# A change to a kernel

A Trainium2 kernel in raw Bass. Each change is traced through the code before it is run; then its result is given, and at the end why.

## The inputs

From the reference program:

~~~python
D_MODEL = 1024
BATCH = 1
SEQ = 512
DEPTH = 1
HEAD_DIM = 64
N_HEADS = D_MODEL // HEAD_DIM
H_A = N_HEADS // 2
H_B = N_HEADS - H_A
G_B = 2
R_B = H_B // G_B
BLK_A = 256
TOPK_A = 3
QC_A = 32
CMP_LEN = 32
CMP_STRIDE = 16
CMP_HIDDEN = 256
SEL_BLK = 64
SEL_TOPK = 16
WINDOW = 512
QC_B = 64
N_BUCKETS = 32
MAX_DIST = 128
FFN_HIDDEN = ((8 * D_MODEL // 3 + 255) // 256) * 256
ADA_CHUNKS = 6
PAD_MULT = 256
W_IN_COLS = 3 * H_A * HEAD_DIM + H_B * HEAD_DIM + 6 * G_B * HEAD_DIM + 3 * H_B
NEG = -1e30
BIG = 1e9
EPS = 1e-6
kernel_name = 'hymba_moba_nsa_t5bias_adaln_swiglu'
_drawn_inputs = setup_inputs
def setup_inputs(seed: int = 0) -> dict:
    key = jax.random.key(seed)
    ks = jax.random.split(key, 24)
    L, D, DH = DEPTH, D_MODEL, HEAD_DIM
    def nrm(k, shape, s):
        return jax.random.normal(k, shape, jnp.float32) * s
    def gain(k, shape):
        return 1.0 + 0.05 * jax.random.normal(k, shape, jnp.float32)
    return {
        'x': nrm(ks[0], (BATCH, SEQ, D), 1.0),
        'c': nrm(ks[1], (BATCH, D), 1.0),
        'rel_bias': nrm(ks[2], (N_BUCKETS, N_HEADS), 0.5),
        'w_ada': nrm(ks[3], (L, D, ADA_CHUNKS * D), 0.5 * D ** -0.5),
        'b_ada': nrm(ks[4], (L, ADA_CHUNKS * D), 0.01),
        'g_mix': gain(ks[5], (L, D)),
        'w_in': nrm(ks[6], (L, D, W_IN_COLS), D ** -0.5),
        'q_norm_a': gain(ks[7], (L, DH)),
        'k_norm_a': gain(ks[8], (L, DH)),
        'q_norm_b': gain(ks[9], (L, DH)),
        'k_norm_cmp': gain(ks[10], (L, DH)),
        'k_norm_sel': gain(ks[11], (L, DH)),
        'k_norm_win': gain(ks[12], (L, DH)),
        'cmp_pe_k': nrm(ks[13], (L, CMP_LEN, DH), 0.5),
        'cmp_w1_k': nrm(ks[14], (L, CMP_LEN * DH, CMP_HIDDEN), (CMP_LEN * DH) ** -0.5),
        'cmp_w2_k': nrm(ks[15], (L, CMP_HIDDEN, DH), CMP_HIDDEN ** -0.5),
        'cmp_pe_v': nrm(ks[16], (L, CMP_LEN, DH), 0.5),
        'cmp_w1_v': nrm(ks[17], (L, CMP_LEN * DH, CMP_HIDDEN), (CMP_LEN * DH) ** -0.5),
        'cmp_w2_v': nrm(ks[18], (L, CMP_HIDDEN, DH), CMP_HIDDEN ** -0.5),
        'w_out': nrm(ks[19], (L, D, D), D ** -0.5),
        'g_ffn': gain(ks[20], (L, D)),
        'w_gu': nrm(ks[21], (L, D, 2 * FFN_HIDDEN), D ** -0.5),
        'w_down': nrm(ks[22], (L, FFN_HIDDEN, D), FFN_HIDDEN ** -0.5),
    }
def setup_inputs(seed=0):
    import zlib
    import numpy as np
    out = dict(_drawn_inputs(seed))
    spreads = {}
    factors = {'rel_bias': 3.057,
     'b_ada': 5.937,
     'g_mix': 8.0,
     'q_norm_a': 8.0,
     'k_norm_a': 8.0,
     'q_norm_b': 8.0,
     'k_norm_cmp': 8.0,
     'k_norm_sel': 8.0,
     'k_norm_win': 8.0,
     'cmp_pe_k': 8.0,
     'cmp_w1_k': 3.113,
     'cmp_w2_k': 2.994,
     'g_ffn': 3.941}
    for name, (base, spread) in spreads.items():
        noise = np.random.default_rng([zlib.crc32(name.encode()), seed]).standard_normal(out[name].shape)
        drawn = base * np.exp(spread * noise) if base else spread * noise
        out[name] = __import__('jax').numpy.asarray(drawn.astype(out[name].dtype))
    for name, factor in factors.items():
        out[name] = (out[name] * factor).astype(out[name].dtype)
    return out
~~~

## The kernel

This version passes the check below. Parts that the changes do not touch are left out, as marked.

~~~python
import math
from contextlib import ExitStack
import numpy as np
import concourse.bass as bass
from concourse import mybir
F32 = mybir.dt.float32
F32R = mybir.dt.float32r
ALU = mybir.AluOpType
ACT = mybir.ActivationFunctionType
AXX = mybir.AxisListType.X
P = 128
SEQ, D = 512, 1024
T = SEQ // P
KD = D // P
DH = 64
FFN = 2816
NF = FFN // P
# ... lines 18 to 26 left out
W_OUT, W_GU, W_DN = 22, 30, 30 + 2 * NF
N_W = W_DN + NF
N_EARLY = 16
C_C, C_BM, C_GM, C_GF, C_BF, C_GAIN, C_PE = 0, 8, 24, 32, 40, 64, 70
N_COLS = C_PE + 2 * CL // 2
G_QB, G_KSL, G_KWN, G_QA, G_KA, G_KCMP = range(6)
# ... lines 33 to 38 left out
def layer(nc, wst, ada_e, ada_l, xd, cols, shc, oneh, rel, brow, wgl, w1, w2, out):
    bvd = nc.dram_tensor("bias_by_distance", (16, BV), F32, kind="Internal").ap()
    x_v = xd.rearrange("b (t p) d -> p (b t) d", p=P)
    out_v = out.rearrange("b (t p) d -> p (b t) d", p=P)
    with ExitStack() as top:
        def sb(name, shape, dt=F32, ctx=top):
            return ctx.enter_context(nc.sbuf_tensor(name, shape, dt))
        def sem(name):
            return top.enter_context(nc.semaphore(name))
        ps = [top.enter_context(nc.psum_tensor(f"ps{i}", [P, 512], F32)) for i in range(8)]
        par = sb("par", [P, N_COLS])
        shp = sb("shp", [P, 388])
# ... lines 51 to 57 stand in the diff
        am = sb("am", [P, KD])
        modf = sb("modf", [P, 3 * KD])
        modfb = sb("modfb", [P, 3 * KD])
        af = sb("af", [P, KD])
        gq = sb("gq", [P, 2])
        gtm = sb("gtm", [P, D])
# ... lines 64 to 68 left out
        mhi, mlo = hp[:, 0:KD, :], hp[:, KD:2 * KD, :]
        h1hi, h1lo = mhi, mlo
# ... lines 71 to 79 left out
        with ExitStack() as c:
            x0 = sb("x0", [P, T, D], F32, c)
            xn = sb("xn", [P, T, D], F32, c)
# ... lines 83 to 85 left out
        mf = sb("mf", [P, 8, SEQ], F32, ca)
# ... lines 87 to 89 left out
        with ExitStack() as c:
# ... lines 91 to 113 left out
            with ExitStack() as c2:
                hf = sb("hf", [P, 2, SEQ], F32, c2)
# ... lines 116 to 123 left out
        with ExitStack() as c:
            QK = sb("QK", [P, 2, 3, SEQ], F32R, c)
            L = sb("L", [P, 2, LW], F32, c)
            bias = sb("bias", [P, 2, SEQ], F32, c)
# ... lines 128 to 134 left out
        x1 = sb("x1", [P, T, D])
        ob = sb("ob", [P, 2, 512])
        hf2 = sb("hf2", [P, 2, SEQ])
        with ExitStack() as c:
            xn2 = sb("xn2", [P, T, D], F32, c)
        with ExitStack() as c:
            sil = sb("sil", [P, 2, SEQ], F32, c)
            actf = sb("actf", [P, 2, SEQ], F32, c)
            ahi, alo = (sb(n, [P, NF, SEQ], F32R, c) for n in ("ahi", "alo"))
        with ExitStack() as c:
            yT = sb("yT", [P, KD, SEQ], F32, c)
            yo = sb("yo", [P, T, D], F32, c)
        s_par, s_shp, s_x, s_rel, s_gl, s_w2, s_w1, s_brow = map(
            sem, "par_in shp_in x_in rel_in gl_in w2_in w1_in brow_in".split())
        s_raw = [sem(f"raw{i}_in") for i in range(4)]
        s_r2 = [sem(f"ring2_{i}_in") for i in range(4)]
        s_eps, s_silc, s_xss, s_xst, s_xrs, s_xn = map(
            sem, "eps_set silc_done xss_done xst_done xrs_done xn_done".split())
# ... lines 153 to 158 stand in the diff
        s_kvE, s_kst, s_Rz, s_R = map(sem, "kvT_evac kst_in R_zero R_built".split())
        s_pj, s_ev, s_ssr, s_std, s_nrm = map(
            sem, "proj_psum proj_evac ss_done std_done nat_normed".split())
        s_ach = sem("acc_added")
        s_hid, s_gelu, s_kcp, s_kce, s_kcr, s_kcst, s_kcn, s_kctp, s_kcT = map(
            sem, "hid_psum gelu_done kc_psum kc_evac kc_ss kc_std kc_normed kcT_psum kcT_evac".split())
        s_glT, s_gltp = map(sem, "glT_evac gates_psum".split())
        s_glh, s_gll, s_glp, s_sig, s_gq = map(sem, "gl_hi gl_lo gl_psum gates_done gq_done".split())
        s_csc, s_cm, s_cex, s_cpt, s_cpte, s_pvc, s_mixc = map(
            sem, "cs_psum cm_done c_exp pcT_psum pcT_evac pvc_psum mixc_done".split())
        s_tp, s_tpev, s_vz, s_kcz = map(sem, "tp_psum tp_evac vbd_zero kcT_zero".split())
        s_dch, s_begun = map(sem, "dve_chain begun".split())
        s_stg = [sem(f"staged{a}") for a in range(2)]
        s_S, s_L, s_E, s_rch, s_rg, s_P, s_T, s_Phi, s_Plo, s_PV = map(
            sem, "S_psum logits exp_done rec_done rg_done P_scaled PT_psum PT_hi PT_lo PV_psum".split())
        s_kn = sem("nsa_k_staged")
# ... lines 175 to 180 stand in the diff
            sem, "silu_done prod_done a_hi a_lo dn_psum yT_done y_psum yo_done out_done".split())
        s_h2tp, s_hf2, s_h2hi, s_xn2, s_x2ss, s_x2st, s_modf = map(
            sem, "h2_psum hf2_done h2_hi xn2_done x2_ss x2_std modf_done".split())
        block = top.enter_context(nc.Block())
        TP = ([("q", 4 + i) for i in range(4)] + [("gtm", 0), ("kb", 4), ("kb", 5), ("gtm", 1), ("col", 2)]
# ... lines 186 to 188 left out
        N_A = 4
        SLOT = [(w % 4) for w in range(N_W)]
        def raw_count(w):
            return 16 * (N_EARLY // 4 + w // 4 + 1)
        @block.sync
# ... lines 194 to 204 stand in the diff
            sp.dma_start(brow_s, brow).then_inc(s_brow, 16)
            sp.dma_start(glr[:, :, :], wgl).then_inc(s_gl, 16)
            sp.dma_start(w2s[:, :, :, :], w2).then_inc(s_w2, 16)
# ... lines 208 to 214 left out
                else:
                    sp.wait_ge(s_lo, w - 3)
                sp.dma_start(raw[:, SLOT[w], :], wst[w]).then_inc(s_raw[SLOT[w]], 16)
# ... lines 218 to 224 stand in the diff
                    sp.dma_start(w1s[:, :, :], w1[1]).then_inc(s_w1, 16)
                if 4 <= w < 20:
                    late(2 * (w - 4))
                    late(2 * (w - 4) + 1)
            for w in range(W_OUT, W_OUT + 4):
                weights(w)
            top_, low_ = slice(0, 64), slice(64, 128)
            def move(dst, src, done):
                sp.dma_start(dst.bitcast(F32), src.bitcast(F32)).then_inc(done, 16)
            def stage_bias(a, qi):
                sp.dma_start(bias[:, a, :], bass.AP(bvd.tensor, qi * (2 * BV) + a * BV, [[1, P], [1, SEQ]])
                             ).then_inc(s_stg[a], 16)
            def stage(u, a):
                h = slice(64 * a, 64 * a + 64)
# ... lines 239 to 245 left out
            def stage_nsa(r, a):
                h = slice(64 * a, 64 * a + 64)
# ... lines 248 to 279 left out
            sp.dma_start(x1[:, :, :], x_v).then_inc(s_x1in, 16)
            for w in range(W_OUT + 4, W_GU):
# ... lines 282 to 295 left out
        def _(pool):
            nc.gpsimd.memset(eps[:, :], EPS).then_inc(s_eps, 1)
            nc.gpsimd.memset(R[:, :, :, :, :], 0.0).then_inc(s_Rz, 1)
            nc.gpsimd.memset(Vbd[:, :, :, :], 0.0).then_inc(s_vz, 1)
            nc.gpsimd.memset(kcT[:, :, :], 0.0).then_inc(s_kcz, 1)
            def low(w, slot):
# ... lines 302 to 307 stand in the diff
            pool.wait_ge(s_Rz, 1)
            pool.wait_ge(s_par, 16)
            for kv in range(2):
                for g in range(2):
                    win = view(Kst[:, kv, g, :], [[1, CL // 2], [CS // 2, NCMP]])
                    pe_ = view(par[:, C_PE + 16 * kv:C_PE + 16 * kv + 16], [[1, CL // 2], [0, NCMP]])
                    nc.gpsimd.tensor_tensor(R[:, kv, :, g, 0:NCMP], win, pe_, ALU.add).then_inc(s_R, 1)
            for w in range(W_KV, W_OUT + 4):
                low(w, SLOT[w])
            def low_part(n, src, j, hi, lo):
                pool.wait_ge(s_qkh, n + 1)
                pool.sem_inc(s_begun)
                nc.gpsimd.tensor_tensor(hp[:, lo, :], src[:, bass.ds(j, 1), :].rearrange("p o n -> p (o n)"),
                                        hp[:, hi, :].bitcast(F32), ALU.subtract).then_inc(s_qkl, 1)
# ... lines 322 to 329 left out
            def scale(H, a):
                pool.wait_ge(s_rg, H + 1)
                for t in range(T):
                    l_ = L[:, a, L_AT[t]:L_AT[t] + P * (t + 1)]
                    nc.gpsimd.tensor_tensor(l_, l_, view(rg[:, a, t:t + 1], [[0, P * (t + 1)]]), ALU.mult
                                            ).then_inc(s_P, 1)
            def v_low(H, a, V, col):
                pool.wait_ge(s_vh, H + 1)
                pool.sem_inc(s_begun)
                nc.gpsimd.tensor_tensor(VS[:, a, :, DH:2 * DH], V[:, :, bass.ds(col, DH)],
                                        VS[:, a, :, 0:DH].bitcast(F32), ALU.subtract).then_inc(s_vl, 1)
# ... lines 341 to 366 left out
            with pool.Fori(0, (N_W - W_OUT - 4) // 4) as i:
                for r in range(4):
                    low(4 * i + (W_OUT + 4 + r), SLOT[W_OUT + 4 + r])
            for w in range(W_OUT + 4 + (N_W - W_OUT - 4) // 4 * 4, N_W):
                low(w, SLOT[w])
        @block.scalar
        def _(act):
            act.wait_ge(s_par, 16)
            nc.scalar.activation(silc[:, :], par[:, C_C:C_C + KD], ACT.Silu).then_inc(s_silc, 1)
            act.wait_ge(s_x, 16)
            for t in range(T):
                nc.scalar.activation(xn[:, t, :], x0[:, t, :], ACT.Square,
                                     accum_out=xss[:, t:t + 1]).then_inc(s_xss, 1)
            act.wait_ge(s_eps, 1)
            act.wait_ge(s_xss, T)
            nc.scalar.activation(xst[:, :], xss[:, 0:T], ACT.Sqrt, bias=eps[:, :], scale=1.0 / D).then_inc(s_xst, 1)
            act.wait_ge(s_xrs, 1)
            for t in range(T):
                nc.scalar.activation(xn[:, t, :], x0[:, t, :], ACT.Copy, scale=xrs[:, t:t + 1]).then_inc(s_xn, 1)
            act.wait_ge(s_bvp, 1)
            nc.scalar.activation(bvs[:, 0:512], ps[6][0:16, 0:512], ACT.Copy).then_inc(s_bvs, 1)
            nc.scalar.activation(bvs[:, 512:BV], ps[7][0:16, 0:BV - 512], ACT.Copy).then_inc(s_bvs, 1)
# ... lines 389 to 391 left out
            def h_chunk(kk, hbuf, a_col, s_col, tp, hfs, lo_s, n_lo, banks):
                act.wait_ge(tp, kk + 1)
                if kk >= 2:
# ... lines 395 to 403 stand in the diff
            def high_w(w):
# ... lines 405 to 417 stand in the diff
            act.wait_ge(s_kvE, 2)
            for g in range(2):
# ... lines 420 to 422 left out
            high_w(5)
# ... lines 424 to 428 left out
            def square(q, src, width):
                if q >= 2:
                    act.wait_ge(s_ssr, q - 1)
                return nc.scalar.activation(sq[:, q % 2, 0:width], src, ACT.Square)
            def normed_block(blk, b, width, v_dst):
                if b >= 2:
                    act.wait_ge(s_tp, {2: 4, 3: 7}[b])
                for t in range(T):
                    evac(blk, t)
                    nc.scalar.activation(nat[:, b % 2, t, 0:width], ps[t][:, 0:width], ACT.Copy)
                    if v_dst is not None:
                        nc.scalar.activation(v_dst[:, t, :], ps[t][:, width:512], ACT.Copy)
# ... lines 441 to 443 left out
                nc.scalar.activation(stb[:, b, 0:T * h], ssb[:, b, 0:T * h], ACT.Sqrt, bias=eps[:, :],
                                     scale=1.0 / DH).then_inc(s_std, 1)
# ... lines 446 to 483 left out
            nc.scalar.activation(kcq[:, :, :], kc_ps, ACT.Square).then_inc(s_kce, 1)
# ... lines 485 to 489 left out
            nc.scalar.activation(glT[:, :], ps[6][0:24, :], ACT.Copy).then_inc(s_glT, 1)
# ... lines 491 to 501 left out
            for g in range(2):
                h = slice(64 * g, 64 * g + 64)
                nc.scalar.activation(kcT[h, g, :], ps[7][h, 256:288], ACT.Copy,
                                     scale=par[h, C_GAIN + G_KCMP:C_GAIN + G_KCMP + 1]).then_inc(s_kcT, 1)
# ... lines 506 to 517 left out
            for w in (22, 23, 24):
                high_w(w)
            for t in range(T):
                evac(4, t)
                nc.scalar.activation(VA[:, t, :], ps[t][:, :], ACT.Copy).then_inc(s_ev, 1)
            high_w(25)
            for n in range(16, len(TP)):
                evac_tp(n)
            for p in range(4):
                act.wait_ge(s_mct, p + 1)
                nc.scalar.activation(mf[:, 4 + p, :], ps[4 + p][:, :], ACT.Copy).then_inc(s_mcte, 1)
            def high_part(src, j, hi):
                nc.scalar.activation(hp[:, hi, :], src[:, bass.ds(j, 1), :].rearrange("p o n -> p (o n)"), ACT.Copy
# ... lines 531 to 544 left out
            def v_high(a, V, col):
                nc.scalar.activation(VS[:, a, :, 0:DH], V[:, :, bass.ds(col, DH)], ACT.Copy).then_inc(s_vh, 1)
            def exp(H, a, tiles):
                for t in tiles:
                    act.wait_ge(s_L, 4 * H + (t + 1))
                    l_ = L[:, a, L_AT[t]:L_AT[t] + P * (t + 1)]
# ... lines 551 to 556 stand in the diff
                o_ = slice(64 - 64 * a, 128 - 64 * a)
                nc.scalar.activation(tmp[64 * a:64 * a + 64, :], ps[6 + a][o_, :], ACT.Copy).then_inc(s_tmp, 1)
            def half(H, a, v_next, prev=None, scores=True):
                act.wait_ge(s_PV, H + 1)
                for t in range(T):
                    act.wait_ge(s_T, 4 * H + (t + 1))
                    nc.scalar.activation(PThi[:, 0:t + 1, P * t:P * t + P],
                                         ps[4 + t % 2][:, 0:P * (t + 1)].rearrange("p (j q) -> p j q", q=P),
                                         ACT.Copy).then_inc(s_Phi, 1)
# ... lines 566 to 594 left out
                        q_high_nsa(i + 1, STGN * i + (STG * N_A + STGN))
                    half(4 * i + (2 * N_A + 2 * br + 1), 1, (VB, 128 - 128 * br), prev=2 * i + 2 * N_A if br else None)
            for br in range(2):
# ... lines 598 to 619 stand in the diff
                        w0 = W_GU + 4 + 2 * jj + r
                        act.wait_ge(s_mm, 4 * i + (w0 - 3))
                        high(None, SLOT[w0], 16 * i + raw_count(w0))
                    act.wait_ge(s_mm, 4 * i + (W_GU + 2 * jj + 2))
                    act.wait_ge(s_prod, 2 * i + (jj + 1))
# ... lines 625 to 630 left out
            for w in range(W_DN + 20, N_W):
                high_w(w)
            for dt in range(KD):
                if dt % 2:
                    act.wait_ge(s_dn, dt + 1)
                    nc.scalar.activation(yT[:, dt, :], ps[dt][:, :], ACT.Copy, scale=modfb[:, 16 + dt:17 + dt]
                                         ).then_inc(s_yT, 1)
        @block.vector
        def _(dve):
            chain = [0]
            def link(ins):
                chain[0] += 1
                ins.then_inc(s_dch, 1)
                dve.wait_ge(s_dch, chain[0])
            dve.wait_ge(s_par, 16)
            nc.vector.tensor_scalar(gq[:, 0:1], par[:, C_GAIN + G_QB:C_GAIN + G_QB + 1], SCALE, None, ALU.mult)
            nc.vector.tensor_scalar(gq[:, 1:2], par[:, C_GAIN + G_QA:C_GAIN + G_QA + 1], SCALE, None, ALU.mult
                                    ).then_inc(s_gq, 1)
            def split(kk, hbuf, hi_t, lo_t, hfs, his, los):
                dve.wait_ge(hfs, kk + 1)
                nc.vector.tensor_copy(hi_t[:, kk, :], hbuf[:, kk % 2, :]).then_inc(his, 1)
                dve.wait_ge(his, kk + 1)
                nc.vector.tensor_tensor(lo_t[:, kk, :], hbuf[:, kk % 2, :], hi_t[:, kk, :].bitcast(F32),
                                        ALU.subtract).then_inc(los, 1)
            echain = [0]
            def early(e):
# ... lines 657 to 659 left out
                for c in range(2):
                    w_ = raw[:, e % 4, 512 * c:512 * c + 512]
                    s_ = silc[:, 2 * cp + c:2 * cp + c + 1]
                    if cp == 0 and c == 0:
                        i = nc.vector.tensor_scalar(a_, w_, s_, None, ALU.mult)
                    else:
                        dve.wait_ge(s_each, echain[0])
                        i = nc.vector.scalar_tensor_tensor(a_, w_, s_, a_, ALU.mult, ALU.add)
                    echain[0] += 1
                    i.then_inc(s_each, 1)
            def modulation(hf_):
                dve.wait_ge(s_adamm, hf_ + 1)
                k4 = slice(4 * hf_, 4 * hf_ + 4)
                link(nc.vector.tensor_tensor(modm[:, k4, :], ps[6 + hf_][:, 0:8].rearrange("p (k g) -> p k g", g=2),
                                             par[:, C_BM + 8 * hf_:C_BM + 8 * hf_ + 8]
                                             .rearrange("p (k g) -> p k g", g=2), ALU.add))
                nc.vector.scalar_tensor_tensor(am[:, k4], modm[:, k4, 0:1].rearrange("p k o -> p (k o)"), 1.0,
                                               par[:, C_GM + 4 * hf_:C_GM + 4 * hf_ + 4], ALU.add, ALU.mult
                                               ).then_inc(s_mod, 1)
# ... lines 679 to 682 left out
            nc.vector.reciprocal(xrs[:, :], xst[:, :]).then_inc(s_xrs, 1)
            for e in range(2, 9):
                early(e)
# ... lines 686 to 696 stand in the diff
            achain = [0]
            def late(k):
                j, cp = divmod(k, 4)
                dve.wait_ge(s_r2[k % 4], 16 * (k // 4 + 1))
                a_ = acc[j]
                for c in range(2):
                    w_ = ring2[:, k % 4, 512 * c:512 * c + 512]
                    s_ = silc[:, 2 * cp + c:2 * cp + c + 1]
                    if cp == 0 and c == 0:
                        i = nc.vector.tensor_scalar(a_, w_, s_, None, ALU.mult)
                    else:
                        dve.wait_ge(s_ach, achain[0])
                        i = nc.vector.scalar_tensor_tensor(a_, w_, s_, a_, ALU.mult, ALU.add)
                    achain[0] += 1
                    i.then_inc(s_ach, 1)
            def norm_block(b, h):
                for t in range(T):
                    q = 4 * b + t
                    dve.wait_ge(s_ev, {0: 0, 1: 4, 2: 8, 3: 12}[b] + t + 1)
                    nc.vector.tensor_reduce(ssb[:, b, t * h:t * h + h],
                                            sq[:, q % 2, 0:64 * h].rearrange("p (h d) -> p h d", d=DH), AXX, ALU.add
                                            ).then_inc(s_ssr, 1)
                dve.wait_ge(s_std, b + 1)
                link(nc.vector.reciprocal(rsb[:, b, 0:T * h], stb[:, b, 0:T * h]))
                v = nat[:, b % 2, :, 0:64 * h].rearrange("p t (h d) -> p t h d", d=DH)
                nc.vector.tensor_tensor(v, v, view(rsb[:, b, 0:1], [[h, T], [1, h], [0, DH]]), ALU.mult
# ... lines 723 to 731 left out
            nc.vector.tensor_reduce(kcs[:, 0, :], kcq[:, :, :], AXX, ALU.add).then_inc(s_kcr, 1)
# ... lines 733 to 751 left out
            nc.vector.tensor_tensor(cm[:, :, :], cm[:, :, :], view(cst[:, 0, 0:1], [[1, 32], [0, NC]]),
                                    ALU.subtract).then_inc(s_cm, 1)
# ... lines 754 to 756 left out
            link(nc.vector.tensor_tensor(cst[:, 3, :].rearrange("p (a q t) -> p a q t", a=2, t=T),
                                         cst[:, 2, :].rearrange("p (a q t) -> p a q t", a=2, t=T),
                                         view(gv[:, 0:1, 0:1], [[T, 2], [2 * T, 4], [1, T]]), ALU.mult))
# ... lines 760 to 765 left out
            for p in range(4):
                dve.wait_ge(s_pvc, p + 1)
                nc.vector.tensor_tensor(
                    mixc[:, :, 128 * p:128 * p + 128].rearrange("p t (a d) -> p a t d", a=2),
                    ps[p][:, :].rearrange("p (a t d) -> p a t d", a=2, t=T),
                    view(cst[:, 3, 4 * p:4 * p + 1], [[16, 2], [1, T], [0, DH]]), ALU.mult).then_inc(s_mixc, 1)
            def logits(H, a, staged, tiles=range(T), first=False):
                dve.wait_ge(s_stg[a], staged)
                for t in tiles:
                    w = P * (t + 1)
                    dve.wait_ge(s_S, 4 * H + (t + 1))
                    if not first:
                        dve.wait_ge(s_T, 4 * H + (t - 7))
                    dve.sem_inc(s_begun)
                    b_ = bias[:, a, 0:w][:, ::-1]
                    nc.vector.tensor_tensor_reduce(out=L[:, a, L_AT[t]:L_AT[t] + w], in0=ps[t][:, 0:w], in1=b_,
                                                   scale=-1.0, scalar=3e38, op0=ALU.add, op1=ALU.min,
                                                   accum_out=nmx[:, 4 * a + t:4 * a + t + 1]).then_inc(s_L, 1)
            def factors(H, a, gate):
                dve.wait_ge(s_E, 4 * H + 4)
                dve.sem_inc(s_begun)
                if isinstance(gate, str):
                    nc.vector.reciprocal(rg[:, a, :], sums[:, 4 * a:4 * a + 4]).then_inc(s_rg, 1)
                else:
                    nc.vector.reciprocal(rec[:, a, :], sums[:, 4 * a:4 * a + 4]).then_inc(s_rch, 1)
                    dve.wait_ge(s_rch, H - (2 * N_A - 1))
# ... lines 792 to 797 stand in the diff
                dve.wait_ge(s_tmp, out + 1)
                dve.wait_ge(s_PV, H + 2)
                dve.sem_inc(s_begun)
                if onto:
                    nc.vector.tensor_tensor(m, ps[6 + a][h, :], m, ALU.add).then_inc(s_own, 1)
                    dve.wait_ge(s_own, out - (2 * N_A - 2))
                    nc.vector.tensor_tensor(m, tmp[h, :], m, ALU.add).then_inc(s_cb, 1)
                else:
                    nc.vector.tensor_tensor(m, ps[6 + a][h, :], tmp[h, :], ALU.add).then_inc(s_cb, 1)
            def half(H, a, gate, staged=None, prev=None):
                for t in range(T):
                    dve.wait_ge(s_Phi, 4 * H + (t + 1))
                    hi = PThi[:, 0:t + 1, P * t:P * t + P].bitcast(F32)
                    nc.vector.tensor_tensor(PTlo[:, 0:t + 1, P * t:P * t + P],
                                            ps[4 + t % 2][:, 0:P * (t + 1)].rearrange("p (j q) -> p j q", q=P),
                                            hi, ALU.subtract).then_inc(s_Plo, 1)
# ... lines 814 to 822 left out
            nc.vector.memset(mf[64:128, N_A - 1, :], 0.0).then_inc(s_mfz, 1)
            nc.vector.memset(nmx[:, :], 0.0).then_inc(s_cb, 2)
            nc.vector.memset(rec[:, :, :], 0.0).then_inc(s_Plo, 2)
            nc.vector.memset(rg[:, :, :], 0.0).then_inc(s_PV, 1)
            dve.wait_ge(s_cb, 2)
# ... lines 828 to 831 left out
            logits(0, 0, STG, first=True)
            logits(1, 1, STG, first=True)
# ... lines 834 to 845 left out
            for br in range(2):
                for a in range(2):
# ... lines 848 to 863 stand in the diff
                    c_ = slice(512 * h, 512 * h + 512)
                    if t < T - 1:
                        dve.wait_ge(s_op, 3 * h + t + 1)
                    else:
                        dve.wait_ge(s_mm, W_OUT + 4 * h + 4)
                    if q >= 2:
                        dve.wait_ge(s_x1, q - 1)
                    nc.vector.tensor_tensor(ob[:, q % 2, :], ps[4 + t][:, :], gtm[:, c_], ALU.mult
# ... lines 872 to 881 stand in the diff
            nc.vector.memset(actf[:, 0, 0:1], 0.0).then_inc(s_alo, 2)
            with dve.Fori(0, NF // 2) as i:
                for jj in range(2):
                    dve.wait_ge(s_sil, 2 * i + (jj + 1))
                    dve.wait_ge(s_alo, 2 * i + (jj + 1))
                    nc.vector.tensor_tensor(actf[:, jj, :], ps[2 * jj + 1][:, :], sil[:, jj, :], ALU.mult
                                            ).then_inc(s_prod, 1)
                    dve.wait_ge(s_prod, 2 * i + (jj + 3))
# ... lines 890 to 892 left out
                    nc.vector.tensor_tensor(alo[:, bass.ds(2 * i + jj, 1), :].rearrange("p o n -> p (o n)"),
                                            actf[:, jj, :], a_.bitcast(F32), ALU.subtract).then_inc(s_alo, 1)
            for dt in range(KD):
                if dt % 2 == 0:
                    dve.wait_ge(s_dn, dt + 1)
                    nc.vector.tensor_scalar(yT[:, dt, :], ps[dt][:, :], modfb[:, 16 + dt:17 + dt], None, ALU.mult
                                            ).then_inc(s_nrm, 1)
            for t in range(T):
                for h in range(2):
                    dve.wait_ge(s_ytp, 2 * t + h + 1)
                    nc.vector.tensor_tensor(yo[:, t, 512 * h:512 * h + 512], ps[2 * t + h][:, :],
                                            x1[:, t, 512 * h:512 * h + 512], ALU.add).then_inc(s_yo, 1)
        @block.tensor
        def _(pe):
# ... lines 907 to 914 left out
            def x_chunk(kk):
                if kk >= 4:
                    pe.wait_ge(s_hf, kk - 3)
                for t in range(T):
                    mm = nc.tensor.transpose(ps[kk % 4][:, P * t:P * t + P], xn[:, t, P * kk:P * kk + P], ident)
                mm.then_inc(s_htp, 1)
# ... lines 921 to 923 left out
            for hf_ in range(2):
# ... lines 925 to 931 left out
                if hf_ == 0:
                    for kk in range(4, KD):
# ... lines 934 to 940 stand in the diff
                        kk = 4 * w + k4
                        for i, (s, m) in enumerate(PASSES):
                            mm = nc.tensor.matmul(ps[4 + kv][:, :],
                                                  W2[s][:, SLOT[w], 256 * k4 + P * kv:256 * k4 + P * kv + P],
# ... lines 945 to 947 left out
            def natural(w0, blk, acts, banks, out_sem, ev=None, split=None):
                for r in range(4):
                    pe.wait_ge(s_lo, w0 + r + 1)
                    if split is not None:
                        pe.wait_ge(split, 2 * r + 2)
                    for t in range(T):
                        if r == 0 and ev is not None:
                            ev(t)
                        for k2 in range(2):
                            kk = 2 * r + k2
                            for i, (s, m) in enumerate(PASSES):
                                mm = nc.tensor.matmul(banks[t][:, :], acts[s][:, kk, P * t:P * t + P],
                                                      W2[m][:, SLOT[w0 + r], 512 * k2:512 * k2 + 512],
                                                      start=(kk == 0 and i == 0), stop=(kk == KD - 1 and i == 2))
                        if r == 3 and t < T - 1:
                            mm.then_inc(out_sem, 1)
                    mm.then_inc(s_mm, 1)
# ... lines 965 to 1078 left out
            def scores(H, a, staged, tiles=range(T), first=False, br=None):
                pe.wait_ge(s_stg[a], staged)
                for t in tiles:
# ... lines 1082 to 1087 left out
                    nc.tensor.matmul(ps[t][:, 0:w], q_, k_[1], start=False, stop=True).then_inc(s_S, 1)
            def half(H, a, staged=None, br=None, start=True, stop=True, done=0):
# ... lines 1090 to 1100 left out
                if start:
                    pe.wait_ge(s_cb, done + 1)
# ... lines 1103 to 1109 left out
            scores(0, 0, STG, first=True)
# ... lines 1111 to 1125 left out
                         start=br == 0, stop=br == 1, done=2 * N_A + 6 + a)
            M1 = (mhi, mlo)
            for h in range(2):
                def ev(t, h=h):
# ... lines 1130 to 1150 stand in the diff
                                for q, (s, m) in enumerate(PASSES):
                                    c = 256 * k4 + P * gu
                                    mm = nc.tensor.matmul(ps[2 * jj + gu][:, :], W2[s][:, SLOT[w0], c:c + P],
                                                          M1[m][:, kk, :], start=(kk == 0 and q == 0),
                                                          stop=(kk == KD - 1 and q == 2))
# ... lines 1156 to 1162 stand in the diff
                                              start=(first and q == 0), stop=(last and q == 2))
                    if last:
# ... lines 1165 to 1172 stand in the diff
                    down(4 * i + (W_DN + 2 + r), SLOT[W_DN + 2 + r], 4 * i + (2 + r), False, False)
            for k in range(2 + (NF - 6) // 4 * 4, NF):
                down(W_DN + k, SLOT[W_DN + k], k, False, k == NF - 1)
            pe.wait_ge(s_yT, KD // 2)
            pe.wait_ge(s_nrm, 4 + KD // 2)
            for t in range(T):
                for h in range(2):
                    for q in range(4):
                        dt = 4 * h + q
                        mm = nc.tensor.transpose(ps[2 * t + h][:, P * q:P * q + P], yT[:, dt, P * t:P * t + P], ident)
# ... lines 1183 to 1262 left out
~~~

## The check

Each version is built for the chip and then run in the instruction-level simulator with its race detector on. The run must end, and the outputs must be finite and agree with the reference within bounds. A version can fail by a data race, a semaphore race, a deadlock, NaN or inf, wrong values, a read of memory that it has not written, or a refusal by the build. The simulator fills memory that was never written with NaN and refuses most reads of bytes that still belong to an earlier tile.

## Change 1, to the kernel above

~~~diff
--- before.py
+++ after.py
@@ -51,7 +51,8 @@
         ident, ones = shp[:, S_ID:S_ID + P], shp[:, S_ONE:S_ONE + P]
         eps = sb("eps", [P, 1])
         silc = sb("silc", [P, KD])
-        xss = sb("xss", [P, 2 * T])
+        xss = sb("xss", [P, T])
+        xss2 = sb("xss2", [P, 3 * T])
         xst = sb("xst", [P, T])
         xrs = sb("xrs", [P, T])
         modm = sb("modm", [P, KD, 2])
@@ -153,6 +154,7 @@
         s_bvp, s_bvs, s_bvd = map(
             sem, "bv_psum bv_sbuf bv_dram".split())
         s_each = sem("early_acc_added")
+        s_hlo2 = sem("h_lo_4_to_7")
         s_adamm, s_mod, s_htp, s_hf, s_hhi, s_hlo = map(
             sem, "ada_mm mod_done hT_psum hf_done h_hi h_lo".split())
         s_hi, s_lo, s_mm = map(sem, "w_hi w_lo w_used".split())
@@ -175,6 +177,7 @@
         s_qkh, s_qkl, s_vh, s_vl, s_tmp, s_own, s_cb, s_mct, s_mcte = map(
             sem, "qk_hi qk_lo v_hi v_lo out_moved own_added heads_done mixcT_psum mixcT_evac".split())
         s_mfz = sem("mf_zero")
+        s_x2s = sem("x2_sums")
         s_mhi, s_mlo, s_op, s_ot, s_x1, s_x1in, s_x1sq, s_h2lo = map(
             sem, "m_hi m_lo out_psum out_gated x1_done x1_in x1_sq h2_lo".split())
         s_sil, s_prod, s_ahi, s_alo, s_dn, s_yT, s_ytp, s_yo, s_out = map(
@@ -194,11 +197,12 @@
         def _(sp):
             sp.dma_start(par[:, :], cols).then_inc(s_par, 16)
             sp.dma_start(shp[:, :], shc).then_inc(s_shp, 16)
-            sp.dma_start(x0[:, :, :], x_v).then_inc(s_x, 16)
             sp.dma_start(rel_s[0:32, :], rel).then_inc(s_rel, 16)
             sp.dma_start(rel_s[32:33, :], shc[0:1, S_ONE:S_ONE + 16]).then_inc(s_rel, 16)
             sp.dma_start(oneh_s[:, :], oneh).then_inc(s_rel, 16)
             for e in range(N_EARLY):
+                if e == 4:
+                    sp.dma_start(x0[:, :, :], x_v).then_inc(s_x, 16)
                 if e >= 4:
                     sp.wait_ge(s_each, 2 * (e - 3))
                 sp.dma_start(raw[:, e % 4, :], ada_e[e]).then_inc(s_raw[e % 4], 16)
@@ -218,7 +222,7 @@
             for w in range(W_OUT):
                 weights(w)
                 if w == 4:
-                    sp.wait_ge(s_hlo, KD)
+                    sp.wait_ge(s_hlo2, KD - 4)
                     sp.dma_start(w1s[:, :, :], w1[0]).then_inc(s_w1, 16)
                 if w == 11:
                     sp.wait_ge(s_hid, 1)
@@ -302,6 +306,10 @@
                 pool.wait_ge(s_hi, w + 1)
                 nc.gpsimd.tensor_tensor(wlo[:, slot, :], raw[:, slot, :], whi[:, slot, :].bitcast(F32),
                                         ALU.subtract).then_inc(s_lo, 1)
+            for kk in range(4):
+                pool.wait_ge(s_hhi, kk + 1)
+                nc.gpsimd.tensor_tensor(h1lo[:, kk, :], hf[:, kk % 2, :], h1hi[:, kk, :].bitcast(F32),
+                                        ALU.subtract).then_inc(s_hlo, 1)
             for w in range(W_KV):
                 low(w, SLOT[w])
             pool.wait_ge(s_kst, 128)
@@ -395,9 +403,6 @@
                     act.wait_ge(lo_s, n_lo + kk - 1)
                 nc.scalar.activation(hbuf[:, kk % 2, :], banks[kk % len(banks)][:, :], ACT.Identity,
                                      bias=s_col, scale=a_col).then_inc(hfs, 1)
-            for kk in range(KD):
-                act.wait_ge(s_mod, kk // 4 + 1)
-                h_chunk(kk, hf, am[:, kk:kk + 1], modm[:, kk, 1:2], s_htp, s_hf, s_hlo, 0, ps[0:4])
             def high(w, slot, landed):
                 act.wait_ge(s_raw[slot], landed)
                 nc.scalar.activation(whi[:, slot, :], raw[:, slot, :], ACT.Copy).then_inc(s_hi, 1)
@@ -405,13 +410,21 @@
                 if w >= 4:
                     act.wait_ge(s_mm, w - 3)
                 high(w, SLOT[w], raw_count(w))
-            for w in range(4):
-                high_w(w)
+            for kk in range(KD):
+                act.wait_ge(s_mod, kk // 4 + 1)
+                h_chunk(kk, hf, am[:, kk:kk + 1], modm[:, kk, 1:2], s_htp, s_hf,
+                        s_hlo if kk < 6 else s_hlo2, 0 if kk < 6 else -4, ps[0:4])
+                act.wait_ge(s_hf, kk + 1)
+                nc.scalar.activation(h1hi[:, kk, :], hf[:, kk % 2, :], ACT.Copy).then_inc(s_hhi, 1)
+                if kk in (3, 4):
+                    high_w(kk - 3)
+            high_w(2)
+            high_w(3)
             act.wait_ge(s_gl, 16)
             nc.scalar.activation(glh[:, :, :], glr[:, :, :], ACT.Copy).then_inc(s_glh, 1)
             high_w(4)
             act.wait_ge(s_mm, W_QB)
-            act.wait_ge(s_hlo, KD)
+            act.wait_ge(s_hlo2, KD - 4)
             for kv in range(2):
                 nc.scalar.activation(kcE[:, kv, :, :], ps[4 + kv][:, :].rearrange("p (m r) -> p r m", r=2),
                                      ACT.Copy).then_inc(s_kvE, 1)
@@ -551,6 +564,8 @@
                     c_ = 4 * a + t
                     nc.scalar.activation(l_, l_, ACT.Exp, bias=nmx[:, c_:c_ + 1], scale=-1.0,
                                          accum_out=sums[:, c_:c_ + 1]).then_inc(s_E, 1)
+            def mix_high(kk):
+                nc.scalar.activation(mhi[:, kk, :], mf[:, kk, :], ACT.Copy).then_inc(s_mhi, 1)
             def move(H, a, out):
                 act.wait_ge(s_PV, H + 2)
                 act.wait_ge(s_cb, out + 1)
@@ -598,22 +613,34 @@
                 for a in range(2):
                     half(2 * N_A + 12 + 2 * br + a, a, (VB, (128 * br + 64) if a == 0 else 128) if br + a < 2 else None,
                          prev={(0, 0): 2 * N_A + 5, (1, 1): 2 * N_A + 6}.get((br, a)), scores=br == 0)
+                    if br == 1 and a == 0:
+                        act.wait_ge(s_S, 8 * (N_A + 8))
+                        act.wait_ge(s_cb, 2 * N_A + 2)
+                        mix_high(0)
+                        mix_high(1)
             move(2 * N_A + 15, 1, 2 * N_A + 7)
-            act.wait_ge(s_cb, 4 * N_A + 2)
-            for kk in range(KD):
-                nc.scalar.activation(mhi[:, kk, :], mf[:, kk, :], ACT.Copy).then_inc(s_mhi, 1)
-            for w in range(26, 34):
+            for kk in range(2, KD):
+                act.wait_ge(s_cb, 2 * kk + 4)
+                mix_high(kk)
+            def x1_square(q):
+                c_ = slice(512 * (q // T), 512 * (q // T) + 512)
+                act.wait_ge(s_x1, q + 1)
+                nc.scalar.activation(xn2[:, q % T, c_], x1[:, q % T, c_], ACT.Square,
+                                     accum_out=xss2[:, q:q + 1]).then_inc(s_x1sq, 1)
+            for w in range(26, 33):
                 high_w(w)
+                if w >= 30:
+                    for q in ((0, 1), (2,), (3,))[w - 30]:
+                        x1_square(q)
+            high_w(33)
             for t in range(T):
-                act.wait_ge(s_x1, T + t + 1)
-                nc.scalar.activation(xn2[:, t, :], x1[:, t, :], ACT.Square,
-                                     accum_out=xss[:, T + t:T + t + 1]).then_inc(s_x1sq, 1)
-            act.wait_ge(s_x1sq, T)
-            nc.scalar.activation(xst[:, :], xss[:, T:2 * T], ACT.Sqrt, bias=eps[:, :], scale=1.0 / D
-                                 ).then_inc(s_x2st, 1)
+                x1_square(T + t)
+                act.wait_ge(s_x2s, t + 1)
+                nc.scalar.activation(xst[:, t:t + 1], xss2[:, 2 * T + t:2 * T + t + 1], ACT.Sqrt, bias=eps[:, :],
+                                     scale=1.0 / D).then_inc(s_x2st, 1)
             act.wait_ge(s_modf, 1)
             for kk in range(KD):
-                h_chunk(kk, hf2, af[:, kk:kk + 1], modfb[:, kk:kk + 1], s_h2tp, s_hf2, s_h2lo, 0, ps[4:6])
+                h_chunk(kk, hf2, af[:, kk:kk + 1], modfb[:, kk:kk + 1], s_h2tp, s_hf2, s_h2lo, 0, ps[0:4])
             with act.Fori(0, NF // 2) as i:
                 for jj in range(2):
                     for r in range(2):
@@ -686,11 +713,11 @@
             modulation(0)
             for e in range(9, N_EARLY):
                 early(e)
-                if e % 2 == 0:
-                    split(e // 2 - 5, hf, h1hi, h1lo, s_hf, s_hhi, s_hlo)
             modulation(1)
-            for kk in range(3, KD):
-                split(kk, hf, h1hi, h1lo, s_hf, s_hhi, s_hlo)
+            for kk in range(4, KD):
+                dve.wait_ge(s_hhi, kk + 1)
+                nc.vector.tensor_tensor(h1lo[:, kk, :], hf[:, kk % 2, :], h1hi[:, kk, :].bitcast(F32),
+                                        ALU.subtract).then_inc(s_hlo2, 1)
             dve.wait_ge(s_glh, 1)
             nc.vector.tensor_tensor(gll[:, :, :], glr[:, :, :], glh[:, :, :].bitcast(F32), ALU.subtract
                                     ).then_inc(s_gll, 1)
@@ -792,6 +819,10 @@
                     nc.vector.tensor_tensor(rg[:, a, :], rec[:, a, :],
                                             G[:, bass.ds(gate, 1), :].rearrange("p o t -> p (o t)"), ALU.mult
                                             ).then_inc(s_rg, 1)
+            def mix_low(kk):
+                dve.wait_ge(s_mhi, kk + 1)
+                nc.vector.tensor_tensor(mlo[:, kk, :], mf[:, kk, :], mhi[:, kk, :].bitcast(F32), ALU.subtract
+                                        ).then_inc(s_mlo, 1)
             def add_up(H, a, out, pair, onto=True):
                 h = slice(64 * a, 64 * a + 64)
                 m = mf[h, bass.ds(pair, 1), :].rearrange("p o n -> p (o n)")
@@ -848,16 +879,20 @@
                     half(2 * N_A + 12 + 2 * br + a, a, ((15, 22), (23, None))[br][a],
                          STG * N_A + 4 * STGN if br == 0 else None,
                          {(0, 0): (2 * N_A + 5, 6), (1, 1): (2 * N_A + 6, 7)}.get((br, a)))
+            mix_low(0)
+            mix_low(1)
             add_up(2 * N_A + 15, 1, 2 * N_A + 7, 7)
-            for kk in range(KD):
-                dve.wait_ge(s_mhi, kk + 1)
-                nc.vector.tensor_tensor(mlo[:, kk, :], mf[:, kk, :], mhi[:, kk, :].bitcast(F32), ALU.subtract
-                                        ).then_inc(s_mlo, 1)
+            for kk in range(2, KD):
+                mix_low(kk)
             dve.wait_ge(s_tpev, len(TP))
             link(nc.vector.tensor_tensor(modfb[:, :], modf[:, :], par[:, C_BF:C_BF + 24], ALU.add))
             nc.vector.scalar_tensor_tensor(af[:, :], modfb[:, 8:16], 1.0, par[:, C_GF:C_GF + KD], ALU.add, ALU.mult
                                            ).then_inc(s_modf, 1)
             dve.wait_ge(s_x1in, 16)
+            def normed_x1(t):
+                dve.wait_ge(s_x2st, t + 1)
+                link(nc.vector.reciprocal(xrs[:, t:t + 1], xst[:, t:t + 1]))
+                nc.vector.tensor_scalar(xn2[:, t, :], x1[:, t, :], xrs[:, t:t + 1], None, ALU.mult).then_inc(s_xn2, 1)
             for h in range(2):
                 for t in range(T):
                     q = T * h + t
@@ -872,10 +907,13 @@
                                             ).then_inc(s_ot, 1)
                     dve.wait_ge(s_ot, q + 1)
                     nc.vector.tensor_tensor(x1[:, t, c_], x1[:, t, c_], ob[:, q % 2, :], ALU.add).then_inc(s_x1, 1)
-            dve.wait_ge(s_x2st, 1)
-            link(nc.vector.reciprocal(xrs[:, :], xst[:, :]))
-            for t in range(T):
-                nc.vector.tensor_scalar(xn2[:, t, :], x1[:, t, :], xrs[:, t:t + 1], None, ALU.mult).then_inc(s_xn2, 1)
+                    if h == 1:
+                        dve.wait_ge(s_x1sq, q + 1)
+                        nc.vector.tensor_tensor(xss2[:, 2 * T + t:2 * T + t + 1], xss2[:, t:t + 1],
+                                                xss2[:, q:q + 1], ALU.add).then_inc(s_x2s, 1)
+                        if t:
+                            normed_x1(t - 1)
+            normed_x1(T - 1)
             for kk in range(KD):
                 split(kk, hf2, mhi, mlo, s_hf2, s_h2hi, s_h2lo)
             nc.vector.memset(sil[:, 0, 0:1], 0.0).then_inc(s_prod, 2)
@@ -934,7 +972,7 @@
                         x_chunk(kk)
             H1 = (h1hi, h1lo)
             for w in range(W_T, W_QB):
-                pe.wait_ge(s_hlo, 4 * w + 4)
+                pe.wait_ge((s_hlo, s_hlo2)[w], 4)
                 pe.wait_ge(s_lo, w + 1)
                 for kv in range(2):
                     for k4 in range(4):
@@ -1130,21 +1168,24 @@
                     if h:
                         pe.wait_ge(s_ot, t + 1)
                 natural(W_OUT + 4 * h, 0, M1, ps[4:8], s_op, ev, s_mlo)
-            pe.wait_ge(s_xn2, T)
-            for kk in range(KD):
-                if kk >= 2:
-                    pe.wait_ge(s_hf2, kk - 1)
+            for k4 in range(2):
                 for t in range(T):
-                    mm = nc.tensor.transpose(ps[4 + kk % 2][:, P * t:P * t + P], xn2[:, t, P * kk:P * kk + P], ident)
-                mm.then_inc(s_h2tp, 1)
-            pe.wait_ge(s_h2lo, KD)
+                    pe.wait_ge(s_xn2, t + 1)
+                    for kk in range(4 * k4, 4 * k4 + 4):
+                        if k4 and t == 0:
+                            pe.wait_ge(s_hf2, kk - 3)
+                        mm = nc.tensor.transpose(ps[kk % 4][:, P * t:P * t + P], xn2[:, t, P * kk:P * kk + P], ident)
+                        if t == T - 1:
+                            mm.then_inc(s_h2tp, 1)
             with pe.Fori(0, NF // 2) as i:
                 for jj in range(2):
                     for r in range(2):
                         w0 = W_GU + 2 * jj + r
                         pe.wait_ge(s_lo, 4 * i + (w0 + 1))
+                        pe.wait_ge(s_h2lo, 4 * r + 4)
                         if r == 0:
                             pe.wait_ge(s_prod, 2 * i + (jj + 1))
+                            pe.wait_ge(s_hf2, KD)
                         for gu in range(2):
                             for k4 in range(4):
                                 kk = 4 * r + k4
@@ -1156,7 +1197,9 @@
                         mm.then_inc(s_mm, 1)
             def down(w, slot, k, first, last):
                 pe.wait_ge(s_lo, w + 1)
-                for dt in range(KD):
+                for dt in (4, 5, 6, 7, 0, 1, 2, 3) if first else range(KD):
+                    if first and dt == 0:
+                        pe.wait_ge(s_prod, NF + 2)
                     for q, (s, m) in enumerate(PASSES):
                         rhs = (ahi, alo)[m][:, bass.ds(k, 1), :].rearrange("p o n -> p (o n)")
                         mm = nc.tensor.matmul(ps[dt][:, :], W2[s][:, slot, P * dt:P * dt + P], rhs,
@@ -1165,8 +1208,8 @@
                         mm.then_inc(s_dn, 1)
                 if not last:
                     mm.then_inc(s_mm, 1)
-            pe.wait_ge(s_alo, NF + 2)
             for k in range(2):
+                pe.wait_ge(s_alo, (3, NF + 2)[k])
                 down(W_DN + k, SLOT[W_DN + k], k, k == 0, False)
             with pe.Fori(0, (NF - 6) // 4) as i:
                 for r in range(4):
~~~

### Trace

1. The hunks in order.
- `xss` shrinks to `[P, T]`; `xss2` `[P, 3*T]` is new. Semaphores `s_hlo2` and `s_x2s` are new.
- SP: the `x0` load moves behind the loads for e = 0..3. The `w1s` wait becomes `s_hlo2 >= 4`.
- Pool: low parts of h1 for kk 0..3 come before `low(0)`.
- ACT: makes `h1hi`; `high_w(0)` and `high_w(1)` move between chunks.
- ACT tail: `mix_high` starts earlier; `x1_square` works on half rows; sqrt is per tile; the h2 banks become `ps[0:4]`.
- DVE: h1 splits are removed; low parts for kk 4..7, `mix_low` and `normed_x1` are added.
- PE: `(s_hlo, s_hlo2)[w]`, the h2 transposes, the gate-up waits and the first `down` change.

2. SP order. Does moving `x0` create a cycle? It is issued before `sp.wait_ge(s_each, 2*(e-3))` for e = 4, so nothing holds it except earlier issues. DVE's reciprocal on `xst` needs `s_x`, and `s_x` has no waiter's help to come. No cycle.

3. Reuse of `hf`, two slots. `h_chunk` waits `n_lo + kk - 1` on `lo_s`.
- kk = 2: `s_hlo >= 1`, chunk 0's low part done.
- kk = 4: `s_hlo >= 3`, chunk 2. kk = 5: `s_hlo >= 4`, chunk 3.
- kk = 6: `s_hlo2 >= -4+5 = 1`, which is chunk 4, the first one DVE makes. kk = 7: `s_hlo2 >= 2`.

Each slot's last reader is covered. ACT's own copy out of `hf` is covered too, since the low part waits `s_hhi >= kk+1`. The copy reads a fresh ACT write behind `act.wait_ge(s_hf, kk + 1)`. Only Pool increments `s_hlo` and only DVE `s_hlo2`, so neither count mixes two engines.

4. Can ACT, Pool, DVE and PE lock in the first phase? ACT runs kk 0..3 with `s_mod >= 1`; Pool serves `s_hlo` after its memsets, waiting only `s_hhi`. After kk = 3 ACT stops in `high_w(0)`, which needs raw slot 0 at 16*(4+0+1) = 80, so weight 0 must land in a slot last used by early 12. DVE runs early 9..15 straight after `modulation(0)`; the removed splits were the steps that waited on ACT there, so DVE is now free.

PE's `x_chunk(7)` needs `s_hf >= 4`, given at kk = 3, so the second adaLN half can follow. Then `modulation(1)` gives the `s_mod` that kk = 4 wants. `high_w(1)` after kk = 4 needs only early 13. The weight-load wait itself is left out. No cycle shows.

5. Pool queue: its low parts stand before `low(0)`, and all four need `s_hhi <= 4`, which ACT gives before `high_w(0)`. Operands are SBUF only, so the Trainium skill's rule that GpSimd has no PSUM access is kept.

6. PE's KV projection: `kk = 4*w + k4` with KD = 8 makes w 0 and 1, so the tuple index is legal. w = 0 waits `s_hlo >= 4` (chunks 0..3), w = 1 `s_hlo2 >= 4` (chunks 4..7). `h1hi` is ordered through each low part's own wait on `s_hhi`. The `w1s` load and `kcE` wait `s_hlo2 >= 4`; that also implies Pool's reads of `hf`, as ACT passed `s_hlo >= 4` at kk = 5. Other waits on `s_hlo` in left-out lines cannot be seen.

7. `high_w(0)` now writes `whi`, and Pool `wlo`, while PE still transposes `xn`. Do they share bytes with `xn`? Both live through weight 95, past every scope, while `xn` sits in a closed scope. Their allocation is left out; nothing printed puts them over `xn`.

8. `mix_high(0)` and `mix_high(1)` overwrite `hp`, which scores read. H ends at 2*4+15 = 23, so 24 heads by 4 tiles is 96, and the wait is 8*(4+8) = 96: the very last score. Is it reachable before ACT's `half(23)`? `scores=br == 0` shows that tiles 0 to 2 of the later pair's logits are exponentiated in halves 20 and 21, and the last tile 3 follows in half 22, so all scores precede half 22's end.

`mf` readiness: `s_cb` starts at 2 and `add_up` of `out` makes it out+3, as `move`'s wait out+1 for out-2 agrees. Pair kk needs out 2kk+1, that is 2kk+4. kk = 2 gives 8, kk = 7 gives 18, the old total. Pairs 0 and 1 wait 10. The tail agrees: out 13 is pair 6, out 14 and 15 are pair 7.

9. DVE runs `mix_low(0)` and `mix_low(1)` before `add_up(23, ...)`, waiting `s_mhi` 1 and 2, which ACT gives before half 23. ACT's move of 23 waits `s_PV` and an earlier `s_cb` (16, out 13), not these low parts. `mlo` also follows the `s_S` wait through `s_mhi`. That closes both directions.

10. Squares. Order on ACT: q = 0,1 after w = 30, 2 after 31, 3 after 32, then 4..7; so `s_x1sq >= q+1` means q is done. Is `x1_square(0)` stuck? `high_w(30)` needs `s_mm >= 27`; PE's weight 26 has passed `s_ot >= 4`, so DVE is already at x1. `high_w(33)` needs 30, PE's last output weight, which beyond `s_ot` waits only `s_mlo` and its own `s_lo`.

`xss2` columns: 0..7 from ACT, 8+t from DVE; t = 3 ends at column 11 of 12. Each is written before it is read. `xn2` scratch starts only after `s_x1 >= 1`, which follows `s_mlo >= 8`, so the attention's data and `mf` are finished with.

11. DVE at h = 1, t: adds x1, waits `s_x1sq >= 5+t`, sums, then `normed_x1(t-1)` waits `s_x2st >= t`. ACT's sqrt for t-1 waits `s_x2s >= t`, already given. After t = 3, `normed_x1(3)` waits 4. No cycle. ACT's square of `xn2[:, t]` is finished before DVE overwrites it, by `s_x1sq`.

12. h2 transposes: first trip t = 0..3 into `ps[0..3]`, increments at t = 3 in kk order. The second trip at t = 0 waits `s_hf2 >= kk-3`: 1, 2, 3, 4, exactly the chunk leaving each bank. `banks[kk % len(banks)]` with four banks matches `ps[kk % 4]`. Earlier readers of banks 0..3, the logits, ended long before.

13. Gate-up writes banks 0..3, so ACT's h2 reads matter: `pe.wait_ge(s_hf2, KD)` closes it. r = 0 wants h2lo 4, r = 1 wants 8. `s_prod` starts at 2 after DVE's splits, so `xn2`'s bytes are not reused early either: split 7 follows the last transpose.

14. `down` for k = 0 takes banks 4..7 after `s_alo >= 3` (2 seeded plus item 0). Those banks' last readers, the gated `ob` products, ended before x1. At dt = 0 the wait `s_prod >= NF+2 = 24` means all 22 products, and with them the silu reads, are over. ACT's loop reaches weight 77 on `s_mm >= 74`, needing no `down`, so silu cannot starve. k = 1 waits `s_alo >= 24`. Each bank's start flag falls on its own first matmul, so the Trainium skill's whole-bank clear harms no other group.

15. Weighing. No printed wait is short and no cycle appears. The riskiest new access is the early write of `hp` by `mix_high(0)` while attention is running; `act.wait_ge(s_S, 8 * (N_A + 8))` closes it. What remains is left-out waits on `s_hlo` and the placement of `whi`. The forecast is that the check passes.

Verdict before the run: it passes the check (chance of passing: 85 in 100).

### Result

The version failed with a data race.

~~~text
PsumBankConflict: PSUM bank conflict (core 0): PE WRITE(ps7) and the earlier Activation READ(ps7) both use PSUM bank 7, partitions 0-31, and nothing orders them: the earlier instruction is Activation instruction #394 and engine PE is only synchronized with Activation instructions through #393.
Prior Instruction I-1458 : ACT Activation wait:S[heads_done]>=16 out=[dt.float32@tmp_set+32768:[[512, 64], [1, 512]]] in=[dt.float32@ps7_set:[[512, 64], [1, 512]], 0, 1, 0] func=ActivationFunctionType.Copy  update:S[out_moved]++1
Current Instruction I-4626 :  PE Matmult out=[dt.float32@ps7_set:[[512, 128], [1, 512]]] in=[dt.float32r@whi_set+2048:[[4096, 128], [1, 512]], dt.float32r@hp_set+384:[[8192, 128], [1, 128]]] start_tensor_calc=True stop_tensor_calc=False tile_size=(128, 128) tile_position=(0, 0) 
~~~

## Trying a fix

The message names a PE matmul into ps7 that nothing orders after Activation #394, which reads ps7 into tmp behind heads_done >= 16. That read is `move(2 * N_A + 15, 1, 2 * N_A + 7)`: out 15, so `s_cb` 16. The matmul is the output projection, h = 0, t = 3. There `ev` waits nothing, and r = 0 waits only `s_lo` and `s_mlo >= 2`. Formerly every `mix_high` followed `s_cb >= 18`, so any `s_mlo` covered the last head. The change puts `mix_low(0)` and `mix_low(1)` before DVE's last `add_up`, which reads ps7 too. PE needs both reads finished. `s_cb` ends at 2 + 16 = 18, after that `add_up` and its `s_tmp >= 16`. Waiting at bank 7 alone keeps the early mix parts; bank 6's last `add_up` likely precedes them.

~~~diff
--- before.py
+++ after.py
@@ -1168,4 +1168,6 @@
                     if h:
                         pe.wait_ge(s_ot, t + 1)
+                    elif t == T - 1:
+                        pe.wait_ge(s_cb, 4 * N_A + 2)
                 natural(W_OUT + 4 * h, 0, M1, ps[4:8], s_op, ev, s_mlo)
             for k4 in range(2):
~~~

`s_cb >= 18` comes after DVE's sum of `tmp`, which waits for ACT's move, so PE's first write to ps7 follows both readers. The last move and `add_up` need only attention results that PE has already issued, so no cycle arises. The count is the one the old ACT wait used. The remaining risk is a later fault in the reordered squares, transposes or first `down`, which this race hid; their printed waits recount correctly. Chance of passing: 86 in 100.

The patched version passed the check.

The run confirms that `s_cb >= 18` before bank 7's first matmul closes the race and that no second fault was hidden; the patched version was not run on a chip. The patch cures the fault. It gives up only the early t = 3 part of r = 0, since r = 1 already needs `s_mlo >= 4`, behind the last `add_up`. That bank 6 is safe rests on left-out lines; the try says only "likely".

## Why change 1 failed

The rule comes from the Trainium skill's PSUM page: two engines on one bank and quadrant must be ordered, because the hardware does not arbitrate between them.

Before the change, every copy into `mhi` stood behind `act.wait_ge(s_cb, 4 * N_A + 2)`, so the `s_mlo` that `natural` waits for protected bank 7 as well as the data in `mlo`.

On a chip such a pair can collide, or the sum of half 23 can be lost; that was not run.

The trace in hindsight. Step 9 went wrong, and step 8 stopped short. Step 8 checked only the early write of `hp` and the readiness of `mf`, and both checks hold, though its "24 heads" are 24 halves. Step 9 noted that the last move does not wait on the low parts, yet ended "That closes both directions".

It was assumed that `s_mlo` guarded only `mhi` and `mlo`. No step followed its consumer, `natural(W_OUT + 4 * h, 0, M1, ps[4:8], s_op, ev, s_mlo)`, to its banks. The deleted wait on `s_cb` was counted only for `mf` readiness; which other accesses it ordered was not asked, though the printed lines showed them.

Step 15 therefore named the wrong riskiest access, and its "No printed wait is short" is false: `s_mlo >= 2` at r = 0 is short for bank 7. The patched version adds the missing wait there.

These counts of the trace hold: `s_cb` of out+3, 96 scores, and the `s_hlo2` values. Step 2's reason is garbled, and its claim was not what failed.

To carry over. When a change signals a semaphore earlier for part of the data, list everything the old, later wait ordered, including PSUM banks that the consumer overwrites. Then check each bank's last accesses by other engines against the new signal.
